# A change to a kernel

A Trainium2 kernel in Tile. Each change is traced through the code before it is run; then its result is given, and at the end why.

## The inputs

From the reference program:

~~~python
D_MODEL = 2048
BATCH = 1
SEQ = 512
DEPTH = 1
DEC_BATCH = 8
DEC_SEQ = 1
PAST_LEN = 4096
PAGE_SIZE = 128
HEAD_DIM = 64
N_HEADS = D_MODEL // HEAD_DIM
N_ATT_HEADS = N_HEADS // 2
N_RWKV_HEADS = N_HEADS - N_ATT_HEADS
D_ATT = N_ATT_HEADS * HEAD_DIM
D_RWKV = N_RWKV_HEADS * HEAD_DIM
QKV_COLS = 3 * D_ATT + 3 * D_RWKV
BRANCHES = ((128, 1), (512, 4), (2048, 16))
W_MAX = max(w for w, _ in BRANCHES)
BAND = 128
NUM_BUCKETS = 32
MAX_DISTANCE = W_MAX
ATT_SCALE = HEAD_DIM ** -0.5
D_FF = -(-8 * D_MODEL // (3 * 256)) * 256
D_DECAY_LORA = 64
D_AAA_LORA = 64
D_MV_LORA = 32
D_GATE_LORA = 160
RMS_EPS = 1e-6
GN_EPS = 64e-5
kernel_name = 'hymba_dilated_attn_rwkv7_adaln_step'
~~~

The reference program's inputs, by name, type and shape:

~~~text
x_prompt: float32 [1, 512, 2048]
x_sample: float32 [8, 1, 2048]
c_prompt: float32 [1, 2048]
c_sample: float32 [8, 2048]
cache_k: float32 [1, 8, 2048, 16, 64]
cache_v: float32 [1, 8, 2048, 16, 64]
state_wkv: float32 [1, 8, 16, 64, 64]
state_shift: float32 [1, 8, 2048]
rel_bias: float32 [32, 16]
ada_w: float32 [1, 2048, 12288]
ada_b: float32 [1, 12288]
norm1_g: float32 [1, 2048]
norm2_g: float32 [1, 2048]
w_in: float32 [1, 2048, 6144]
q_norm_g: float32 [1, 64]
k_norm_g: float32 [1, 64]
mu_wag: float32 [1, 3, 2048]
mu_rkv: float32 [1, 3, 1024]
decay_w0: float32 [1, 1024]
decay_w1: float32 [1, 2048, 64]
decay_w2: float32 [1, 64, 1024]
aaa_a0: float32 [1, 1024]
aaa_w1: float32 [1, 2048, 64]
aaa_w2: float32 [1, 64, 1024]
gate_w1: float32 [1, 2048, 160]
gate_w2: float32 [1, 160, 1024]
vres_mu: float32 [0, 2048]
vres_v0: float32 [0, 1024]
vres_w1: float32 [0, 2048, 32]
vres_w2: float32 [0, 32, 1024]
k_k: float32 [1, 1024]
k_a: float32 [1, 1024]
r_k: float32 [1, 16, 64]
lnx_g: float32 [1, 1024]
lnx_b: float32 [1, 1024]
w_out: float32 [1, 2048, 2048]
w_gu: float32 [1, 2048, 11264]
w_down: float32 [1, 5632, 2048]
~~~

## The kernel

This version passes the check below. Parts that the changes do not touch are left out, as marked.

~~~python
import math
import numpy as np
import concourse.bass as bass
import concourse.tile as tile
from concourse import mybir
F32 = mybir.dt.float32
F32R = mybir.dt.float32r
I32 = mybir.dt.int32
AF = mybir.ActivationFunctionType
ALU = mybir.AluOpType
AX = mybir.AxisListType
PSUM = bass.MemoryType.PSUM
DRAM = bass.MemoryType.DRAM
P = 128
D = 2048
KT = D // P
SEQ = 512
NB = 8
TOK = SEQ + NB
TOKS = TOK + NB
HT = TOK // 2
HS = TOKS // 2
NH = 16
NPR = 8
E = 64
DFF = 5632
FT = DFF // P
DRW = 1024
W_CACHE = 2048
NPOS = 321
POS = ((128, 1920, 1), (96, 1536, 4), (96, 0, 16))
C1 = -0.5 * math.exp(-0.5)
NEG = -1.0e30
RMS_EPS = 1e-6
GN_EPS = 64e-5
def _bucket(d):
    if d < 16:
        return d
    return min(31, 16 + int(math.log(d / 16) / math.log(2048 / 16) * 16))
def _mult(d):
    return int(d <= 128) + int(d % 4 == 0 and d <= 512) + int(d % 16 == 0 and d <= 2048)
def constants():
# ... lines 43 to 49 left out
    c[:, 384:512] = np.tile(np.concatenate([lt, le], 1), (2, 1))
    c[:, 512:640] = np.tile(np.concatenate([le, lt], 1), (2, 1))
    c[:, 640:768] = (np.arange(128) % 64) != 0
    m1 = (s // 32 == t // 32) & (s // 16 % 2 == 0) & (t // 16 % 2 == 1)
    c[:, 768:832] = np.tile(m1, (2, 1))
# ... lines 55 to 66 left out
def hymba_step(tc, a):
    nc = tc.nc
    ve, ac, gp, pe, sp = nc.vector, nc.scalar, nc.gpsimd, nc.tensor, nc.sync
# ... lines 70 to 74 left out
    def mm(out, lhsT, rhs, start=True, stop=True):
        pe.matmul(out, lhsT=lhsT, rhs=rhs, start=start, stop=stop)
# ... lines 77 to 79 left out
    def strassen(mkpool, sfx, ht, NX=8, RAW=2, HL=3, PC=2, PT=1, S4="ps", placed=None):
# ... lines 81 to 83 left out
        def psf(name, tag="ps"):
            return (psG if tag == "ps" else psF).tile([P, 512], F32, tag=tag, name=name, bufs=1)
        def pair_tile(name, tag="pc"):
            return (pt_ if tag == "pt" else tp).tile([P, 2, 2 * ht], F32, tag=tag, name=name, bufs=dict(pc=PC, pt=PT).get(tag, 1))
        def act_blocks(t, name):
            if placed:
                i = turn_[0] % NX
                x = xp[i].tile([P, 2, 7, ht], F32R, tag=f"x{i}", name=f"x7_{name}", bufs=1)
                turn_[0] += 1
            else:
                x = xp.tile([P, 2, 7, ht], F32R, tag="x7", name=f"x7_{name}", bufs=NX)
# ... lines 95 to 105 left out
        def columns(src):
            def load(raw, k, name):
                sp.dma_start(raw.rearrange("p (k m) c -> p k (m c)", k=2), src[k * P : (k + 2) * P, :].rearrange("(k p) m -> p k m", p=P))
            return load
        def product(load, kpairs, xs, name, hook=None):
            M = {m: psf(f"{name}{m}", m) for m in order}
            last = len(xs) - 1
            for i0 in range(0, len(xs), 2):
                nb = min(2, len(xs) - i0)
                tw = wf.tile([P, 2, 8, P], F32, tag="raw", name=f"{name}w{i0}", bufs=RAW)[:, :nb]
# ... lines 116 to 120 left out
                for j in range(nb):
                    i, x = i0 + j, xs[i0 + j]
                    w = wf.tile([P, 2, 7, P], F32R, tag="hl", name=f"{name}hl{i}", bufs=HL)
# ... lines 124 to 147 left out
    with ExitStack() as top:
        def pools(stack):
            return lambda name, bufs=1, **kw: stack.enter_context(tc.tile_pool(reuse_waits="tile", name=name, bufs=bufs, **kw))
        LEFT, RIGHT = "left", "right"
# ... lines 152 to 156 left out
        ident = cp.tile([P, P], F32, name="ident")
        ac.dma_start(ident, a["cst"][:, 0:128])
        bd = ep.tile([P, P], F32, name="bd")
        ac.dma_start(bd, a["cst"][:, 256:384])
        sel4 = ep.tile([P, 32], F32, name="sel4")
        ve.tensor_reduce(sel4, ident.rearrange("p (g e) -> p e g", g=4), axis=AX.X, op=ALU.add)
        def tr(out, in_, n=P):
            pe.transpose(out, in_=in_, identity=ident[:n, 0:n])
        def rsqrt(y, t, x):
            ve.tensor_scalar(y.bitcast(I32), x.bitcast(I32), 1, None, op0=ALU.logical_shift_right)
            ve.tensor_scalar(y.bitcast(I32), y.bitcast(I32), -1, 1597463007, op0=ALU.mult, op1=ALU.add)
            for _ in range(3):
                ve.tensor_mul(t, y, y)
                ve.scalar_tensor_tensor(t, in0=t, scalar=-0.5, in1=x, op0=ALU.mult, op1=ALU.mult)
                ve.scalar_tensor_tensor(y, in0=t, scalar=1.5, in1=y, op0=ALU.add, op1=ALU.mult)
        modT = cp.tile([P, 64, 9], F32, name="modT")
        modS = []
        vT = ep.tile([P, 256], F32, name="vT")
        n2g = cp.tile([P, KT], F32, name="n2g")
        adab = ep.tile([P, 96], F32, name="adab")
# ... lines 177 to 181 left out
        omr = ep.tile([P, 24], F32, name="omr")
        nkk = ep.tile([P, 8], F32, name="nkk")
        oka = ep.tile([P, 8], F32, name="oka")
        A1 = cp.tile([P, KT, 9], F32, name="A1")
        xsT = cp.tile([P, KT, NB], F32, name="xsT")
        mixs = cp.tile([P, KT, NB], F32, name="mixs")
        gs = ep.tile([P, NPR, NB], F32, name="gs")
        rnq = ep.tile([P, NPR, 4, 2], F32, name="rnq")
        ppl = ep.tile([P, NPR, 8], F32, name="ppl")
        c_st = ep.tile([P, KT, 32], F32, name="c_st")
        ones = cp.tile([P, P], F32, name="ones")
        def ada_steps(blk, raws, ptile, copy, split=8, per=1):
# ... lines 194 to 212 left out
        def ada_side(blk, split=KT):
            fill_raw = lambda name, k=0: wf.tile([P, 4, P], F32, tag="raw", name=f"raw_{name}", bufs=NRAW).rearrange("p a b -> p (a b)")
            return ada_steps(blk, fill_raw, psf, fill_raw, split)
        def step(gens):
            while gens:
                try:
                    next(gens[0])
                    return
                except StopIteration:
                    gens.pop(0)
        NRAW, NRAWF, NLW, NRA = 5, 5, 3, 2
        AQ = sp
        pha = mid.enter_context(ExitStack())
        tp, wf, xp, psF, psf, pair_tile, act_blocks, columns, product, combine = strassen(lambda name, **kw: pools(pha)(name, **{"side": RIGHT, **kw}), "a", HS, PC=3)
        pp_ = pools(pha)("par")
        omw = pp_.tile([P, 48], F32, name="omw")
        w0h = pp_.tile([P, 8], F32, name="w0h")
        a0h = pp_.tile([P, 8], F32, name="a0h")
        smp = pp_.tile([P, NPR, 5, NB], F32, name="smp")
        gqk = pp_.tile([P, 2], F32, name="gqk")
# ... lines 233 to 236 left out
        lacc = [la.tile([P, 2, 2 * HS], F32, name=f"lacc{g}") for g in range(2)]
        def lora_part(g, q, n):
            def load(raw, k, name):
                w = la.tile([P, 2, P], F32, tag="lw", name=f"lw_{name}", bufs=NLW)
# ... lines 241 to 252 left out
            M = product(load, kp_h[k2], x7[k2], f"l{g}_{q}")
# ... lines 254 to 257 left out
        with tc.tile_pool(reuse_waits="tile", name="start", bufs=1) as st:
            rows128 = lambda ap: bass.AP(tensor=ap.tensor, offset=0, ap=[[P, int(np.prod(ap.shape)) // P], [1, P]])
            modS.append(st.tile([P, 32, 9], F32, name="modS"))
            crow = st.tile([P, 2, P], F32, name="crow")
            sp.dma_start(crow[:, 0, :], rows128(a["c_sample"]))
            sp.dma_start(crow[:KT, 1, :], rows128(a["c_prompt"]))
            vrows = st.tile([P, 2, P], F32, name="vrows")
# ... lines 265 to 272 left out
            srow = st.tile([P, 2, P], F32, name="srow")
# ... lines 274 to 278 left out
            thc = st.tile([P, 9, KT], F32, name="thc")
# ... lines 280 to 285 left out
            XK = ((0, 7), (7, 14), (14, 16))
            xts = [xp.tile([P, 14 * HS], F32, tag="x7", name=f"xb{i}", bufs=8) for i in range(3)]
            spare = xts[2][:, 8 * P : 28 * P].rearrange("p (n c) -> p n c", c=4 * P)
            turn = [0]
            def raws(name, g):
                turn[0] += 1
                i = turn[0] % (5 + NRA)
                if i < 5:
                    return spare[:, i]
                return st.tile([P, 512], F32, tag="rawa", name=f"raw_{name}", bufs=NRA)
            def copies(name):
                return st.tile([P, 512], F32, tag="adac", name=f"raw_{name}", bufs=1)
            started = {}
            def ada(blk):
                g = started.pop(blk, None) or ada_steps(blk, raws, psf, copies)
                return next(g, None), started.setdefault(blk, g)
            ada(4)
            xbs = []
            ssq = st.tile([P, 6, 4], F32, name="ssq")
# ... lines 305 to 324 left out
            xsn = st.tile([P, KT, NB], F32, name="xsn")
            shT = st.tile([P, KT, NB], F32, name="shT")
            xsq = st.tile([P, P], F32, name="xsq")
            rs8 = st.tile([P, 3, NB], F32, name="rs8")
# ... lines 329 to 340 left out
            nsh = st.tile([P, KT + NB * KT], F32, name="nsh")
            hs4 = st.tile([P, KT, 2 * NB], F32, name="hs4")
            ve.tensor_copy(hs4[:, :, NB:], shT)
            def x_pair(k):
                i, xb = next((i, x) for i, x in enumerate(xbs) if XK[i][0] <= k < XK[i][1])
                t = pair_tile(f"h{k}", "pc")
                for j in range(2):
                    kk = k + j
                    i, xb = next((i, x) for i, x in enumerate(xbs) if XK[i][0] <= kk < XK[i][1])
                    pt = psf(f"px{kk}", ("M4", "M5", "M3", "M7")[kk % 4])
                    for b in range(4):
                        tr(pt[:, b * 128 : (b + 1) * 128], xb[:, b, (kk - XK[i][0]) * P : (kk - XK[i][0] + 1) * P])
                    ac.copy(t[:, j, :SEQ], pt)
                return t
# ... lines 355 to 379 left out
            nso = st.tile([P, 2, P], F32, name="nso")
# ... lines 381 to 393 left out
        mixd = [dr.tile([2, P, SEQ], F32, name=f"mixd{i}") for i in range(NPR)]
        wsd = dr.tile([5, NB, DRW], F32, name="wsd")
        BLK = E * E + E
        nds = [dr.tile([16, BLK], F32, name=f"nd{i}") for i in range(2)]
        xds = [dr.tile([2, 16, BLK], F32, name=f"xd{i}") for i in range(2)]
        lsd = dr.tile([NPR, 3, P, TOK], F32, name="lsd")
        sqd = dr.tile([3, NPR, NB, P], F32, name="sqd")
        prd = dr.tile([3, NPR, P, SEQ], F32, name="prd")
        rvd = dr.tile([NPR, P, SEQ], F32, name="rvd")
        abd = dr.tile([2, NPR, P, 2 * SEQ], F32, name="abd")
        bvd = dr.tile([NPR, P, SEQ], F32, name="bvd")
        pqd = dr.tile([3, NPR, P, SEQ], F32, name="pqd")
        tabd = dr.tile([NH, 640], F32, name="tabd")
        skew = dr.tile([NH, P, 640], F32, name="skew")
        hb = (slice(0, 64), slice(64, 128))
        OT, OR, OX = ve, ve, ve
        DQ, DB, DN = sp, ac, sp
        NW2 = 2
        NBIG, ADA, ADB, SD, SE, SF = 4, 8, 24, 2, 4, 2
        with tc.tile_pool(reuse_waits="tile", name="lora", bufs=1) as lp:
            def lt(name, n=TOK):
                return pair_tile(name)[:, 0, :n]
# ... lines 416 to 420 left out
            zdt = lambda name: lp.tile([P, TOK], F32R, name=name)
# ... lines 422 to 440 left out
            wst = wf.tile([P, 2, 8, P], F32, tag="raw", name="w32", bufs=2).rearrange("p x a c -> p (x a) c")
# ... lines 442 to 444 left out
            for i in range(2):
                k8 = slice(8 * i, 8 * i + 8)
                wm = wst[:, 4 + 4 * i : 8 + 4 * i].rearrange("p a (k m e) -> p (a k) m e", m=2, e=32)
                w4 = wf.tile([P, 2, 7, P], F32R, tag="hl", name=f"w4{i}", bufs=3).rearrange("p x a e -> p (x a) e")[:, :8]
# ... lines 449 to 454 left out
            sel = tp.tile([P, HS], F32, tag="m1", name="sel", bufs=1)[:, :192].rearrange("p (m i e) -> p m i e", m=2, i=3)
# ... lines 456 to 484 left out
            def w2_tile(name, srcs):
                raw = la.tile([P, 2, P], F32, tag="lw", name=f"w2r{name}", bufs=NLW).rearrange("p a b -> p (a b)")
                hi, lo = (lp.tile([P, 2 * P], F32R, tag=f"w2{x}", name=f"w2{x}{name}", bufs=NW2) for x in "hl")
                row = 0
                for x in srcs:
                    sp.dma_start(raw[row : row + x.shape[0]], x)
                    row += x.shape[0]
                ac.copy(hi[:row], raw[:row])
                return raw, hi, lo
# ... lines 494 to 536 left out
        with tc.tile_pool(reuse_waits="tile", name="pre", bufs=1) as ip:
            smask = ip.tile([P, P], F32, name="smask")
            ac.dma_start(smask, a["cst"][:, 640:768])
            big = lambda name: ip.tile([P, SEQ], F32, tag="big", name=name, bufs=NBIG)
            hf_ = lambda tag, name, w=256: ip.tile([P, w], F32, tag=tag, name=name, bufs=1)
# ... lines 542 to 563 left out
            def rwkv_pre(pr, hf):
# ... lines 565 to 583 left out
                rq = ip.tile([P, 4], F32, tag="prq", name=f"rq{pr}{hf}", bufs=2)
# ... lines 585 to 591 left out
                AR, BK = hf_("pAR", f"pAR{pr}{hf}", 512), hf_("pBK", f"pBK{pr}{hf}", 512)
# ... lines 593 to 613 left out
            def attn_in(q, j, c):
                pr0 = 2 * q
                if j < 2:
# ... lines 617 to 626 left out
                    st_ = ip.tile([P, 3, 2, 5, 2], F32, tag="ast", name=f"ast{q}{j}", bufs=2)
# ... lines 628 to 638 left out
                smq = ip.tile([NB, 256], F32, tag="smq", name=f"smq{q}{j}", bufs=1)
# ... lines 640 to 673 left out
            def sample_in():
                for p in range(0, NPR, 4):
                    pw = psf(f"pw{p}")
                    for i in range(4):
                        tr(pw[:40, i * P : (i + 1) * P], smp[:, p + i].rearrange("p s b -> p (s b)"))
                    smt = big(f"smt{p}")[:40]
                    ve.tensor_copy(smt, pw[:40])
                    DQ.dma_start(wsd[:, :, p * P : (p + 4) * P].rearrange("s b c -> (s b) c"), smt)
                    yield
            def bias_table():
                oh = pair_tile("oh", "ps").rearrange("p a t -> p (a t)")[:33, :640]
                DQ.dma_start(oh, a["oh"][:, :640])
                rb = ip.tile([33, NH], F32, name="rb0")
# ... lines 687 to 697 left out
            def side():
                count[0] += 1
                step(urgent)
                if count[0] % SD == 0:
                    step(lazy or idle)
# ... lines 703 to 716 left out
        with ExitStack() as wk_stack:
# ... lines 718 to 722 left out
            NPS, NPA, NPT, NPG, SP, SPL, PER = 1, 2, 2, 1, 1, 8, 4
            NAR, NGM, NDB, NX2, NAG, NMT = 4, 6, 5, 1, 2, 1
            R1, R2, R3, NI, NXI, NBT = 1, 0, 0, 2, 1, 2
            NTA, NTB, NTC, NZ, NL, NKV, NRA = 6, 5, 5, 6, 2, 3, 2
            psC = wk_stack.enter_context(tc.tile_pool(reuse_waits="tile", name="psC", bufs=1, space=PSUM, side=RIGHT))
            psB = wk_stack.enter_context(tc.tile_pool(reuse_waits="tile", name="psB", bufs=1, space=PSUM))
            ps = lambda name: psC.tile([P, 512], F32, tag="ps", name=name, bufs=NPS)
            psa = lambda name: psB.tile([P, 512], F32, tag="psa", name=name, bufs=NPA)
            pst = lambda name: psB.tile([P, 512], F32, tag="pst", name=name, bufs=NPT)
            pss_ = lambda name: psB.tile([P, 512], F32, tag="pss", name=name, bufs=1)
            pa = lambda name: psB.tile([P, 512], F32, tag="pa", name=name, bufs=NPG)
            psd_ = lambda name: psB.tile([P, 512], F32, tag="psd", name=name, bufs=1)
            psf_, psz, LT = pss_, ps, 0
            def tl(tag, bufs, w=TOKS, wk=wk):
                return lambda name, n=w: wk.tile([P, w], F32, tag=tag, name=name, bufs=bufs)[:, :n]
# ... lines 738 to 740 left out
            tsq, tao = tl("sq", 2, 256), tl("ao", 2, SEQ)
            tar, tbk, dg, dkv, dd = tl("ar", NAR, 1024, wl), tl("bk", 2, 1024, wi), tl("gm", NGM, 1024, wl), tl("kv", NKV, 1024), tl("db", NDB, 1024, wl)
            dbk = tl("dbk", NBT, 1024, wl) if R3 else dd
            ti = tl("i16", NI, 512, wi) if R1 else tb
# ... lines 745 to 749 left out
            def sm(name, shape, bufs=2, tag=None):
                return wk.tile(shape, F32, tag=tag or name, name=name, bufs=bufs)
            cst = wi.tile([P, 576], F32, name="cst")
            ac.dma_start(cst[:, :256], a["cst"][:, 384:640])
            ac.dma_start(cst[:, 256:], a["cst"][:, 768:])
            perm = wx.tile([P, P], F32, name="perm")
            ac.dma_start(perm, a["cst"][:, 128:256])
            gmask = cst[:, :256].rearrange("p (a b) -> p a b", a=2)
            m1 = cst[:, 256:320]
            eye16 = cst[:, 320:576]
            ohs = wk.tile([33, NPOS], F32, name="ohs")
            rbx = wk.tile([33, NPR, NB, 2], F32, name="rbx")
# ... lines 762 to 764 left out
            DB.dma_start(rb[:32, :], a["rel_bias"])
            ve.tensor_copy(rbx, rb.rearrange("p (r h) -> p r h", h=2).unsqueeze(2).to_broadcast([33, NPR, NB, 2]))
            todo = []
            raws = lambda name, g: wk.tile([P, PER, 512], F32, tag="rawa", name=f"raw_{name}", bufs=NRA)
            copies = lambda name: wk.tile([P, 512], F32, tag="adac", name=name, bufs=1)
            todo += [ada_steps(b, raws, psd_, copies, SPL, PER) for b in range(ADA, ADB)]
            def fill(n=1):
                for _ in range(n):
                    step(todo)
            late = []
            OK, OE, OA, OB, OW, OG = gp, gp, gp, gp, ve, ve
            eye2 = wi.tile([P, E], F32, name="eye2")
            ve.tensor_add(eye2, ident[:, 0:64], ident[:, 64:128])
            Sall = [wl.tile([P, 9, P], F32, name=f"Sall{i}") for i in range(2)]
            for x in Sall:
                gp.memset(x, 0.0)
            def rwkv_pair(pr):
                AR, BK, bv = tar(f"AR{pr}"), tbk(f"BK{pr}"), tbv(f"bv{pr}")
                sp.dma_start(BK, abd[1, pr])
                sp.dma_start(AR, abd[0, pr])
                ARv = AR.rearrange("p (b s t) -> p b s t", s=4, t=E)
                UV = dd(f"UV{pr}").rearrange("p (c h e) -> p c h e", h=2, e=E)
                UVf = UV.rearrange("p (b c) h e -> p b c (h e)", c=2)
                vsrc = rvd[pr].rearrange("p (b e) -> p b e", b=4)
                sp.dma_start(UVf[64:, :, 0, :], vsrc[:64])
                sp.dma_start(UVf[:64, :, 1, :], vsrc[64:])
                sp.dma_start(bv, bvd[pr])
                GM = [dg(f"GM{pr}{i}").rearrange("p (c b h t) -> p c b h t", b=2, c=2, h=2) for i in range(2)]
                for i in range(2):
                    for h in range(2):
                        rows = slice(h * 64, h * 64 + 64)
                        pg = pa(f"pg{pr}{i}{h}").rearrange("p (b c t) -> p c b t", b=2, c=2)
                        for b in range(2):
                            for c in range(2):
                                cc = slice((4 * i + 2 * b + c) * 128, (4 * i + 2 * b + c + 1) * 128)
                                mm(pg[:, c, b, :], BK[rows, cc], AR[rows, cc])
                        ve.tensor_tensor(GM[i][:, :, :, h], pg, gmask.unsqueeze(2).to_broadcast([P, 2, 2, P]), op=ALU.mult)
                def gm(b, c, h, rows, cols):
                    return GM[b // 2][rows, c, b % 2, h, cols]
                nd, xd = nds[pr % 2], xds[pr % 2]
                for c in range(2):
                    for i in range(2):
                        DN.dma_start(nd[c * 8 + 4 * i : c * 8 + 4 * i + 4, : E * E].rearrange("i (s t) -> s i t", t=E),
                                     GM[i].rearrange("p c b h t -> p c (b h) t")[hb[c], c, :, hb[c]])
                dap = lambda ap, x, o, dims: bass.AP(tensor=ap.tensor, offset=ap.offset + x * 16 * BLK + o, ap=dims)
                i16 = ti(f"i16{pr}", 512)[:64]
# ... lines 811 to 813 left out
                XI = xi.rearrange("p (x e) -> p x e", x=2)
                X = XI[:, 0, :].rearrange("p (s t) -> p s t", t=16)
# ... lines 816 to 819 left out
                for s in range(6, -1, -1):
                    n = 7 - s
                    tv = tmp[:, : 128].rearrange("p (m e) -> p m e", m=2)[:, :, : n * n].rearrange("p m (t s) -> p m t s", t=n)
                    ve.tensor_tensor(tv, I8[:, :, s, s + 1 : 8].unsqueeze(2).to_broadcast([64, 2, n, n]),
                                     X8[:, :, s + 1 : 8, s + 1 : 8].rearrange("p m s t -> p m t s"), op=ALU.mult)
                    ve.tensor_reduce(X8[:, :, s, s + 1 : 8], tv, axis=AX.X, op=ALU.add)
                t3 = tmp.rearrange("p (s t k) -> p s t k", s=8, t=8)
                sh8 = [64, 8, 8, 8]
                ve.tensor_tensor(t3, I16[:, 0:8, 8:16].unsqueeze(2).to_broadcast(sh8),
                                 X[:, 8:16, 8:16].rearrange("p k t -> p t k").unsqueeze(1).to_broadcast(sh8), op=ALU.mult)
                ex = XI[:, 1, 0:64].rearrange("p (s t) -> p s t", t=8)
                ve.tensor_reduce(ex, t3, axis=AX.X, op=ALU.add)
                ve.tensor_tensor(t3, X[:, 0:8, 0:8].unsqueeze(2).to_broadcast(sh8),
                                 ex.rearrange("p k t -> p t k").unsqueeze(1).to_broadcast(sh8), op=ALU.mult)
                ve.tensor_reduce(X[:, 0:8, 8:16], t3, axis=AX.X, op=ALU.add)
                ve.tensor_copy(XI[:, 1, :].rearrange("p (t s) -> p t s", s=16), X.rearrange("p s t -> p t s"))
                XX = [txx(f"XX{pr}{x}", 512).rearrange("p (i t) -> p i t", t=E) for x in range(2)]
                for x in range(2):
                    DN.dma_start(dap(xd, x, 0, [[16 * E + 16, 64], [E, 16], [1, 16]]), XI[:, x, :].rearrange("p (s t) -> p s t", t=16))
                for x in range(2):
                    for c in range(2):
                        DN.dma_start(XX[x][hb[c]], xd[x, c * 8 : c * 8 + 8, : E * E].rearrange("i (s t) -> s i t", t=E))
                E1 = tb(f"E1{pr}", 512).rearrange("p (b h t) -> p b h t", b=4, h=2)
                for c in range(2):
                    for i in range(2):
                        OE.tensor_tensor(E1[hb[c], 2 * i : 2 * i + 2], GM[i][hb[c], c, :, :, hb[c]],
                                         m1[hb[c]].unsqueeze(1).unsqueeze(1).to_broadcast([64, 2, 2, E]), op=ALU.mult)
                E1f = E1.rearrange("p b h t -> p (b h) t")
                pq = psa(f"pq{pr}").rearrange("p (i t) -> p i t", t=E)
                for c in range(2):
                    for i in range(8):
                        mm(pq[hb[c], i, :], E1f[hb[c], i, :], XX[1][hb[c], i, :])
                Q = tb(f"Q{pr}", 512).rearrange("p (i t) -> p i t", t=E)
                ac.copy(Q, pq)
                px = psa(f"px{pr}").rearrange("p (i t) -> p i t", t=E)
                pxt = psa(f"pxt{pr}").rearrange("p (i t) -> p i t", t=E)
                for c in range(2):
                    for i in range(8):
                        mm(px[hb[c], i, :], Q[hb[c], i, :], XX[0][hb[c], i, :])
                        mm(pxt[hb[c], i, :], XX[0][hb[c], i, :], Q[hb[c], i, :])
                X2 = wi.tile([P, 512], F32, tag="x2", name=f"X2{pr}", bufs=NX2).rearrange("p (i t) -> p i t", t=E)
                X2T = tb(f"X2T{pr}", 512).rearrange("p (i t) -> p i t", t=E)
                ve.tensor_add(X2, XX[0], px)
                ve.tensor_add(X2T, XX[1], pxt)
                pq2 = psa(f"pq2{pr}").rearrange("p (i t) -> p i t", i=8)
                for c in range(2):
                    top_, bot = slice(c * 64, c * 64 + 32), slice(c * 64 + 32, c * 64 + 64)
                    for i in range(8):
                        mm(pq2[bot, i, :32], gm(i // 2, c, i % 2, top_, slice(c * 64 + 32, c * 64 + 64)), X2T[top_, i, :32])
                Q2 = tq2(f"Q2{pr}", 256).rearrange("p (i t) -> p i t", i=8)
                px2 = psa(f"px2{pr}").rearrange("p (i t) -> p i t", i=8)
                for c in range(2):
                    top_, bot = slice(c * 64, c * 64 + 32), slice(c * 64 + 32, c * 64 + 64)
                    ac.copy(Q2[bot], pq2[bot, :, :32])
                    for i in range(8):
                        mm(px2[top_, i, :32], Q2[bot, i, :], X2[bot, i, 32:])
                    ve.tensor_copy(X2[top_, :, 32:], px2[top_, :, :32])
                BKt = dbk(f"BKt{pr}").rearrange("p (c e) -> p c e", c=8)
                for q in range(2):
                    pbk = psa(f"pbk{pr}{q}")
                    for c in range(4):
                        tr(pbk[:, c * 128 : (c + 1) * 128], BK[:, (4 * q + c) * 128 : (4 * q + c + 1) * 128])
                    ac.copy(BKt[:, 4 * q : 4 * q + 4, :], pbk.rearrange("p (c e) -> p c e", c=4))
                AG = wi.tile([P, 8, 2, E], F32, tag="ag", name=f"AG{pr}", bufs=NAG)
                pat = psa(f"pat{pr}")
                for c in range(2):
                    for b in range(4):
                        mm(pat[hb[c], b * 128 : (b + 1) * 128], ARv[:, b, 3 * c, :], ident)
                ac.copy(AG[:, :, 1, :], pat.rearrange("p (i e) -> p i e", e=E))
                pgv = psa(f"pgv{pr}")
                for c in range(2):
                    for i in range(8):
                        mm(pgv[hb[c], i * 64 : i * 64 + 64], gm(i // 2, c, i % 2, hb[1 - c], hb[c]), UV[hb[1 - c], i // 2 * 2 + c, i % 2, :])
                ac.copy(AG[:, :, 0, :], pgv.rearrange("p (i e) -> p i e", e=E))
                XA = txa(f"XA{pr}", 512).rearrange("p (b h e) -> p b h e", b=4, h=2)
                for q in range(2):
                    pu = psa(f"pu{pr}{q}").rearrange("p (b h x e) -> p b h x e", b=2, h=2, x=2)
                    for c in range(2):
                        for i in range(4):
                            mm(pu[hb[c], i // 2, i % 2], X2[hb[c], 4 * q + i, :], AG[hb[c], 4 * q + i])
                    for c in range(2):
                        ac.copy(UV[hb[c], 4 * q + c : 4 * q + 4 : 2], pu[hb[c], :, :, 0, :])
                    ac.copy(XA[:, 2 * q : 2 * q + 2], pu[:, :, :, 1, :])
                Mt = wl.tile([P, 4, 2, E], F32, tag="mt", name=f"Mt{pr}", bufs=NMT)
                for c in range(2):
                    pxa = psa(f"pxa{pr}{c}")
                    for i in range(8):
                        o_ = i // 2 * 64
                        mm(pxa[hb[i % 2], o_ : o_ + 64], AG[hb[c], i, 1, :], X2[hb[c], i, :])
                    for i in range(8):
                        b, h = i // 2, i % 2
                        o_ = 256 + b * 64
                        mm(pxa[hb[h], o_ : o_ + 64], XA[hb[c], b, h, :], BKt[hb[c], 2 * b + c, h * 64 : h * 64 + 64])
                    ac.copy(ARv[:, :, 3 * c, :], pxa[:, :256].rearrange("p (b t) -> p b t", b=4))
                    ve.tensor_tensor(Mt[:, :, c, :], pxa[:, 256:].rearrange("p (b t) -> p b t", b=4),
                                     eye2.unsqueeze(1).to_broadcast([P, 4, E]), op=ALU.add)
                return lambda: chain(pr, AR, Mt, UV, BKt, GM, gm, bv)
            def chain(pr, AR, Mt, UV, BKt, GM, gm, bv):
                S = Sall[pr % 2]
# ... lines 919 to 921 left out
                for ch in range(8):
                    for h in range(2):
                        mm(pc_[hb[h], ch, :], BKt[:, ch, h * 64 : h * 64 + 64], UV[:, ch, h, :], start=True, stop=(ch == 0))
                    if ch:
                        for h in range(2):
                            mm(pc_[hb[h], ch, :], Mt[hb[h], ch // 2, ch % 2, :], S[hb[h], ch, hb[h]], start=False, stop=True)
                    for h in range(2):
                        ac.activation(S[hb[h], ch + 1, hb[h]], pc_[hb[h], ch, :], AF.Copy, scale=ppl[hb[h], pr, ch : ch + 1])
                if LT == 1 and late:
                    late.pop()()
                Y = tcn(f"Y{pr}", 512).rearrange("p (b e) -> p b e", b=4)
                for q in range(2):
                    zy = psz(f"zy{pr}{q}").rearrange("p (c e) -> p c e", c=4)
                    for c in range(4):
                        if q or c:
                            mm(zy[:, c, :], AR[:, (4 * q + c) * 128 : (4 * q + c + 1) * 128], S[:, 4 * q + c, :])
                    for c in range(2):
                        n0 = 2 if q == 0 and c == 0 else 0
                        u = UV[hb[c], 4 * q + c + n0 : 4 * q + 4 : 2].rearrange("p b h e -> p b (h e)")
                        ve.tensor_add(u, u, zy[hb[c], c + n0 :: 2, :])
                    q2 = slice(2 * q, 2 * q + 2)
                    if q == 0:
                        gp.memset(Y[64:, 0], 0.0)
                    for c in range(2):
                        n0 = 1 if q == 0 and c == 0 else 0
                        ac.copy(Y[hb[1 - c], 2 * q + n0 : 2 * q + 2], zy[hb[1 - c], c + 2 * n0 :: 2, :])
                    z2 = psz(f"z2{pr}{q}").rearrange("p (b e) -> p b e", b=4)
                    for c in range(4):
                        b, R_ = 2 * q + c // 2, hb[1 - c % 2]
                        for h in range(2):
                            mm(z2[R_, c // 2, h * 64 : h * 64 + 64], gm(b, c % 2, h, slice(0, 128), R_), UV[:, 4 * q + c, h, :])
                    ve.tensor_add(Y[:, q2], Y[:, q2], z2[:, :2])
                if LT == 2 and late:
                    late.pop()()
                def finish():
                    pf = psf_(f"pf{pr}")
                    for h in range(2):
                        mm(pf[:64, h * 64 : h * 64 + 64], S[:, 8, hb[h]], ident[:, hb[h]])
                    so = wx.tile([64, P], F32, tag="so", name=f"so{pr}", bufs=1)
                    ve.tensor_copy(so, pf[:64, :128])
# ... lines 962 to 964 left out
                    st_ = wx.tile([P, 3, 8], F32, tag="gst", name=f"gst{pr}", bufs=2)
                    ve.tensor_reduce(st_[:, 0, :], Yg, axis=AX.X, op=ALU.add)
                    ve.tensor_scalar(st_[:, 0, :], st_[:, 0, :], 1.0 / E, None, op0=ALU.mult)
                    OG.tensor_tensor(Yg, Yg, st_[:, 0, :].unsqueeze(2).to_broadcast([P, 8, E]), op=ALU.subtract)
                    y2 = tcn(f"y2{pr}", 512).rearrange("p (i e) -> p i e", e=E)
                    ac.activation(y2, Yg, AF.Square)
                    ve.tensor_reduce(st_[:, 0, :], y2, axis=AX.X, op=ALU.add)
                    ve.tensor_scalar(st_[:, 0, :], st_[:, 0, :], 1.0 / E, GN_EPS, op0=ALU.mult, op1=ALU.add)
                    rsqrt(st_[:, 1, :], st_[:, 2, :], st_[:, 0, :])
                    OG.tensor_tensor(Yg, Yg, st_[:, 1, :].unsqueeze(2).to_broadcast([P, 8, E]), op=ALU.mult)
                    gg = tcn(f"gg{pr}", SEQ)
                    sp.dma_start(gg, lsd[pr, 2, :, :SEQ])
# ... lines 977 to 985 left out
            def rwkv_sample():
                T5 = tt("T5", 320).rearrange("p (j e) -> p j e", j=5)
                sp.dma_start(T5, wsd.rearrange("s b (h e) -> (b h) s e", e=E))
                ph = tt("ph", 320).rearrange("p (j e) -> p j e", j=5)
                for j, n in enumerate(("k_k", "k_a", "r_k", "lnx_g", "lnx_b")):
                    DB.dma_start(ph[:, j, :], bass.AP(tensor=a[n].tensor, offset=0, ap=[[0, NB], [E, NH], [1, E]]))
                r, k, v, w, aa = (T5[:, j, :] for j in range(5))
# ... lines 993 to 1009 left out
                for q in range(4):
                    qi = slice(16 * q, 16 * q + 16)
                    S = dkv(f"S{q}").rearrange("p (i j) -> p i j", j=E)
                    tm = dkv(f"tm{q}").rearrange("p (i j) -> p i j", j=E)
                    sa = sm("sa", [P, 16])
                    sp.dma_start(S, Sv[:, qi, :])
                    bj = lambda x: x.unsqueeze(1).to_broadcast([P, 16, E])
                    bi = lambda x: x.unsqueeze(2).to_broadcast([P, 16, E])
                    ve.tensor_tensor(tm, S, bj(a1), op=ALU.mult)
                    ve.tensor_reduce(sa, tm, axis=AX.X, op=ALU.add)
                    ve.tensor_tensor(S, S, bj(w), op=ALU.mult)
                    ve.tensor_tensor(tm, bi(sa), bj(b0), op=ALU.mult)
                    ve.tensor_tensor(S, S, tm, op=ALU.add)
                    gp.tensor_tensor(tm, bi(v[:, qi]), bj(kp), op=ALU.mult)
                    ve.tensor_tensor(S, S, tm, op=ALU.add)
                    DB.dma_start(So[:, qi, :], S)
                    ve.tensor_tensor(tm, S, bj(r), op=ALU.mult)
                    ve.tensor_reduce(y[:, qi], tm, axis=AX.X, op=ALU.add)
                ve.tensor_reduce(ss[:, 3:4], y, axis=AX.X, op=ALU.add)
                ve.tensor_scalar(ss[:, 3:4], ss[:, 3:4], 1.0 / E, None, op0=ALU.mult)
# ... lines 1030 to 1041 left out
                for h in range(2):
                    rows = slice(h * 64, h * 64 + 64)
                    ve.tensor_mul(mixs[rows, NPR:, :], pyv[rows, h], gs[rows])
            kc = a["cache_k"][0].rearrange("b w h e -> w b (h e)")
            vc = a["cache_v"][0].rearrange("b w h e -> w b (h e)")
            def attn_pair(pr):
                c0 = pr * P
                q, kn, vt_ = (tqk(f"{n}{pr}") for n in ("aq", "ak", "av"))
                for j, x in enumerate((q, kn, vt_)):
                    sp.dma_start(x, pqd[j, pr])
                vt_ = vt_.rearrange("p (b e) -> p b e", b=4)
                rn = rnq[:, pr]
                at = tao(f"at{pr}", SEQ)
                Ts = []
                for h in range(2):
                    T = wk.tile([P, 512], F32, tag="T", name=f"T{pr}{h}", bufs=2)
                    sp.dma_start(T, bass.AP(tensor=skew.tensor, offset=skew[2 * pr + h].offset + 127, ap=[[639, P], [1, 512]]))
                    Ts.append(T)
                zs, zts = {}, {}
                def scores(qi):
                    nk = 128 * (qi + 1)
                    for h in range(2):
                        hr = slice(h * 64, h * 64 + 64)
                        pz = pst(f"pz{pr}{h}{qi}")
                        mm(pz[:, :nk], q[hr, qi * 128 : (qi + 1) * 128], kn[hr, :nk])
                        z = tz(f"z{pr}{h}{qi}", nk)
                        ve.scalar_tensor_tensor(z, in0=pz[:, :nk], scalar=rn[:, qi, h : h + 1], in1=Ts[h][:, 384 - 128 * qi :],
                                                op0=ALU.mult, op1=ALU.add)
                        mx = sm("mx", [P, 3], 4)
                        ve.tensor_reduce(mx[:, 0:1], z, axis=AX.X, op=ALU.max, negate=True)
                        ac.activation(z, z, AF.Exp, bias=mx[:, 0:1], accum_out=mx[:, 1:2])
                        ve.reciprocal(mx[:, 2:3], mx[:, 1:2])
                        ac.activation(z, z, AF.Copy, scale=mx[:, 2:3])
                        zs[qi, h] = z
                def values(qi):
                    nk = 128 * (qi + 1)
                    for h in range(2):
                        pzt = pst(f"pzt{pr}{h}{qi}")
                        for j in range(qi + 1):
                            tr(pzt[:, j * 128 : (j + 1) * 128], zs[qi, h][:, j * 128 : (j + 1) * 128])
                        zt = tz(f"zt{pr}{h}{qi}", nk)
                        ac.copy(zt, pzt[:, :nk])
                        zts[qi, h] = zt
                    po = pst(f"po{pr}{qi}")
                    for h in range(2):
                        hr = slice(h * 64, h * 64 + 64)
                        for j in range(qi + 1):
                            mm(po[hr, :128], vt_[:, j, hr], zts[qi, h][:, j * 128 : (j + 1) * 128], start=(j == 0), stop=(j == qi))
                    ve.tensor_copy(at[:, qi * 128 : (qi + 1) * 128], po[:, :128])
                scores(0)
                scores(1)
# ... lines 1093 to 1100 left out
                DB.dma_start(qb, bass.AP(tensor=sqd.tensor, offset=sqd[0, pr].offset, ap=[[0, P], [1, 1024]]))
                def rows(src, j, i, name):
                    n, row0, step = POS[i]
                    t = dkv(name)
                    tv = t.rearrange("p (b e) -> p b e", b=NB)
                    sp.dma_start(tv[:n], src[row0 : row0 + (n - 1) * step + 1 : step, :, c0 : c0 + P])
                    if i == 2:
                        sp.dma_start(t[n : n + 1, :], sqd[j, pr].rearrange("b e -> (b e)").unsqueeze(0))
                        n += 1
                    return t, n
                lg = sm("lg", [P, 3, 16], 1)
                pz = pss_(f"pzs{pr}")
                o0 = 0
                for i in range(3):
                    K, n = rows(kc, 1, i, f"K{pr}{i}")
                    OK.tensor_mul(K[:n], K[:n], qb[:n])
                    ve.tensor_reduce(lg[:n, i, :], K[:n].rearrange("p (g e) -> p g e", e=E), axis=AX.X, op=ALU.add)
                    mm(pz[:16, o0 : o0 + n], lg[:n, i, :], ident[:n, 0:n], start=True, stop=False)
                    mm(pz[:16, o0 : o0 + n], rbx[:, pr].rearrange("p b h -> p (b h)"), ohs[:, o0 : o0 + n], start=False, stop=True)
                    o0 += n
                mx = sm("mxs", [16, 3], 1)
                z = tz(f"zs{pr}", NPOS)[:16]
                ve.tensor_reduce(mx[:, 0:1], pz[:16, :NPOS], axis=AX.X, op=ALU.max, negate=True)
                ac.activation(z, pz[:16, :NPOS], AF.Exp, bias=mx[:, 0:1], accum_out=mx[:, 1:2])
                ve.reciprocal(mx[:, 2:3], mx[:, 1:2])
                ve.tensor_scalar(z, z, mx[:, 2:3], None, op0=ALU.mult)
# ... lines 1127 to 1129 left out
                o0 = 0
                for i, n in enumerate((128, 96, 97)):
                    tr(pzt[:n, i * 16 : i * 16 + 16], z[:, o0 : o0 + n], 16)
                    ac.copy(pt_[:n, i, :16], pzt[:n, i * 16 : i * 16 + 16])
                    o0 += n
                pov = pss_(f"pov{pr}")
                for i in range(3):
                    V, n = rows(vc, 2, i, f"V{pr}{i}")
                    for j in range(4):
                        mm(pov[32 * j : 32 * j + 32, :256], pt_[:n, i, :], V[:n, j * 256 : j * 256 + 256],
# ... lines 1140 to 1149 left out
            HC, HR, HA, HF, HS_ = 3000, 0, 0, 0, 0
            def at_priority(n, f, *args):
                if not n:
                    return f(*args)
                with tc.high_priority(offset=n):
                    return f(*args)
            chains = [None] * NPR
            SEQ_ = "f2 r0 r1 c0 a0 f3 r2 c1 S a1 f3 r3 c2 a2 f3 r4 c3 a3 f3 r5 c4 a4 f3 r6 c5 a5 f3 r7 c6 a6 f3 c7 L a7 f3 f99"
# ... lines 1158 to 1174 left out
        tp, wf, xp, psF, psf, pair_tile, act_blocks, columns, product, combine = strassen(
            pool, "f", HT, placed=(wts_, xpool, tmp_, sB, pt_), PT=2, S4="pt")
        NRAW = NRAWF
        count = [0]
        rest = [[ada_side(b) for b in range(ADB, 20)], [ada_side(b, SF) for b in range(max(ADB, 20), 24)]]
        def fill_f(i):
            def hook():
                count[0] += 1
                if count[0] % SE == 0:
                    step(rest[i])
            return hook
        y = yp.tile([P, KT, TOK], F32, name="y")
# ... lines 1187 to 1193 left out
        ssum = sB.tile([P, TOK], F32, name="ssum")
        for u in range(KT // 2):
            M = product(columns(w_out[:, u * 256 : (u + 1) * 256]), kp_o, xs, f"o{u}", hook=fill_f(0))
# ... lines 1197 to 1222 left out
        po = psF.tile([P, 512], F32, tag="M1", name="n2", bufs=1)
# ... lines 1224 to 1226 left out
        rt = sB.tile([P, 3, 5], F32, name="rt")
# ... lines 1228 to 1233 left out
        rs2 = [psF.tile([P, 512], F32, tag=order[1 + i], name=f"rs2{i}", bufs=1) for i in range(2)]
# ... lines 1235 to 1254 left out
        actd = [dr.tile([P, 2, TOK], F32, name=f"actd{u}") for u in range(FT // 2)]
# ... lines 1256 to 1264 left out
        YD = 2
# ... lines 1266 to 1295 left out
        for i in range(4):
            pt = psF.tile([P, 512], F32, tag=order[i], name=f"pys{i}", bufs=1)
# ... lines 1298 to 1302 left out
_INS = ["x_prompt", "x_sample", "c_prompt", "c_sample", "cache_k", "cache_v", "state_wkv", "state_shift", "rel_bias",
# ... lines 1304 to 1306 left out
_OUTS = [("y_prompt", (1, 512, 2048)), ("y_sample", (8, 1, 2048)),
# ... lines 1308 to 1311 left out
def kernel(**inputs):
# ... lines 1313 to 1317 left out
    for name, x in [(n, inputs[n]) for n in _INS] + [("cst", cst), ("oh", oh)]:
        x = np.ascontiguousarray(x)
        arrays[f"in_{name}"] = x
        args[name] = nc.dram_tensor(f"in_{name}", x.shape, mybir.dt.from_np(x.dtype), kind="ExternalInput").ap()
    for name, shape in _OUTS:
        args[name] = nc.dram_tensor(f"out_{name}", shape, F32, kind="ExternalOutput").ap()
# ... lines 1324 to 1328 left out
~~~

## The check

Each version is built for the chip and then run in the instruction-level simulator with its race detector on. The run must end, and the outputs must be finite and agree with the reference within bounds. A version can fail by a data race, a semaphore race, a deadlock, NaN or inf, wrong values, a read of memory that it has not written, or a refusal by the build. The simulator fills memory that was never written with NaN and refuses most reads of bytes that still belong to an earlier tile. Tile gives a tile its slot at its first write; tiles of one tag take their slots in the order in which the code first writes them, while other ready work may be reordered; a deadlock over slots is found when the kernel is built.

## Change 1, to the kernel above

~~~diff
--- before.py
+++ after.py
@@ -791,14 +791,13 @@
                 sp.dma_start(bv, bvd[pr])
                 GM = [dg(f"GM{pr}{i}").rearrange("p (c b h t) -> p c b h t", b=2, c=2, h=2) for i in range(2)]
                 for i in range(2):
-                    for h in range(2):
-                        rows = slice(h * 64, h * 64 + 64)
-                        pg = pa(f"pg{pr}{i}{h}").rearrange("p (b c t) -> p c b t", b=2, c=2)
-                        for b in range(2):
-                            for c in range(2):
-                                cc = slice((4 * i + 2 * b + c) * 128, (4 * i + 2 * b + c + 1) * 128)
-                                mm(pg[:, c, b, :], BK[rows, cc], AR[rows, cc])
-                        ve.tensor_tensor(GM[i][:, :, :, h], pg, gmask.unsqueeze(2).to_broadcast([P, 2, 2, P]), op=ALU.mult)
+                    for b in range(2):
+                        pg = pa(f"pg{pr}{i}{b}").rearrange("p (c h t) -> p c h t", c=2, h=2)
+                        for c in range(2):
+                            cc = slice((4 * i + 2 * b + c) * 128, (4 * i + 2 * b + c + 1) * 128)
+                            for h in range(2):
+                                mm(pg[:, c, h, :], BK[hb[h], cc], AR[hb[h], cc])
+                        ve.tensor_tensor(GM[i][:, :, b], pg, gmask.unsqueeze(2).to_broadcast([P, 2, 2, P]), op=ALU.mult)
                 def gm(b, c, h, rows, cols):
                     return GM[b // 2][rows, c, b % 2, h, cols]
                 nd, xd = nds[pr % 2], xds[pr % 2]
@@ -846,33 +845,36 @@
                                          m1[hb[c]].unsqueeze(1).unsqueeze(1).to_broadcast([64, 2, 2, E]), op=ALU.mult)
                 E1f = E1.rearrange("p b h t -> p (b h) t")
                 pq = psa(f"pq{pr}").rearrange("p (i t) -> p i t", t=E)
-                for c in range(2):
-                    for i in range(8):
+                for i in range(8):
+                    for c in range(2):
                         mm(pq[hb[c], i, :], E1f[hb[c], i, :], XX[1][hb[c], i, :])
                 Q = tb(f"Q{pr}", 512).rearrange("p (i t) -> p i t", t=E)
                 ac.copy(Q, pq)
                 px = psa(f"px{pr}").rearrange("p (i t) -> p i t", t=E)
                 pxt = psa(f"pxt{pr}").rearrange("p (i t) -> p i t", t=E)
-                for c in range(2):
-                    for i in range(8):
+                for i in range(8):
+                    for c in range(2):
                         mm(px[hb[c], i, :], Q[hb[c], i, :], XX[0][hb[c], i, :])
+                for i in range(8):
+                    for c in range(2):
                         mm(pxt[hb[c], i, :], XX[0][hb[c], i, :], Q[hb[c], i, :])
                 X2 = wi.tile([P, 512], F32, tag="x2", name=f"X2{pr}", bufs=NX2).rearrange("p (i t) -> p i t", t=E)
                 X2T = tb(f"X2T{pr}", 512).rearrange("p (i t) -> p i t", t=E)
                 ve.tensor_add(X2, XX[0], px)
                 ve.tensor_add(X2T, XX[1], pxt)
                 pq2 = psa(f"pq2{pr}").rearrange("p (i t) -> p i t", i=8)
-                for c in range(2):
-                    top_, bot = slice(c * 64, c * 64 + 32), slice(c * 64 + 32, c * 64 + 64)
-                    for i in range(8):
-                        mm(pq2[bot, i, :32], gm(i // 2, c, i % 2, top_, slice(c * 64 + 32, c * 64 + 64)), X2T[top_, i, :32])
+                ht_ = [(slice(c * 64, c * 64 + 32), slice(c * 64 + 32, c * 64 + 64)) for c in range(2)]
+                for i in range(8):
+                    for c, (top_, bot) in enumerate(ht_):
+                        mm(pq2[bot, i, :32], gm(i // 2, c, i % 2, top_, bot), X2T[top_, i, :32])
                 Q2 = tq2(f"Q2{pr}", 256).rearrange("p (i t) -> p i t", i=8)
                 px2 = psa(f"px2{pr}").rearrange("p (i t) -> p i t", i=8)
-                for c in range(2):
-                    top_, bot = slice(c * 64, c * 64 + 32), slice(c * 64 + 32, c * 64 + 64)
+                for top_, bot in ht_:
                     ac.copy(Q2[bot], pq2[bot, :, :32])
-                    for i in range(8):
+                for i in range(8):
+                    for top_, bot in ht_:
                         mm(px2[top_, i, :32], Q2[bot, i, :], X2[bot, i, 32:])
+                for top_, bot in ht_:
                     ve.tensor_copy(X2[top_, :, 32:], px2[top_, :, :32])
                 BKt = dbk(f"BKt{pr}").rearrange("p (c e) -> p c e", c=8)
                 for q in range(2):
@@ -882,36 +884,38 @@
                     ac.copy(BKt[:, 4 * q : 4 * q + 4, :], pbk.rearrange("p (c e) -> p c e", c=4))
                 AG = wi.tile([P, 8, 2, E], F32, tag="ag", name=f"AG{pr}", bufs=NAG)
                 pat = psa(f"pat{pr}")
-                for c in range(2):
-                    for b in range(4):
+                for b in range(4):
+                    for c in range(2):
                         mm(pat[hb[c], b * 128 : (b + 1) * 128], ARv[:, b, 3 * c, :], ident)
                 ac.copy(AG[:, :, 1, :], pat.rearrange("p (i e) -> p i e", e=E))
                 pgv = psa(f"pgv{pr}")
-                for c in range(2):
-                    for i in range(8):
+                for i in range(8):
+                    for c in range(2):
                         mm(pgv[hb[c], i * 64 : i * 64 + 64], gm(i // 2, c, i % 2, hb[1 - c], hb[c]), UV[hb[1 - c], i // 2 * 2 + c, i % 2, :])
                 ac.copy(AG[:, :, 0, :], pgv.rearrange("p (i e) -> p i e", e=E))
                 XA = txa(f"XA{pr}", 512).rearrange("p (b h e) -> p b h e", b=4, h=2)
                 for q in range(2):
                     pu = psa(f"pu{pr}{q}").rearrange("p (b h x e) -> p b h x e", b=2, h=2, x=2)
-                    for c in range(2):
-                        for i in range(4):
+                    for i in range(4):
+                        for c in range(2):
                             mm(pu[hb[c], i // 2, i % 2], X2[hb[c], 4 * q + i, :], AG[hb[c], 4 * q + i])
                     for c in range(2):
                         ac.copy(UV[hb[c], 4 * q + c : 4 * q + 4 : 2], pu[hb[c], :, :, 0, :])
                     ac.copy(XA[:, 2 * q : 2 * q + 2], pu[:, :, :, 1, :])
                 Mt = wl.tile([P, 4, 2, E], F32, tag="mt", name=f"Mt{pr}", bufs=NMT)
+                pxa = [psa(f"pxa{pr}{c}") for c in range(2)]
+                for i in range(8):
+                    o_ = i // 2 * 64
+                    for c in range(2):
+                        mm(pxa[c][hb[i % 2], o_ : o_ + 64], AG[hb[c], i, 1, :], X2[hb[c], i, :])
+                for i in range(8):
+                    b, h = i // 2, i % 2
+                    o_ = 256 + b * 64
+                    for c in range(2):
+                        mm(pxa[c][hb[h], o_ : o_ + 64], XA[hb[c], b, h, :], BKt[hb[c], 2 * b + c, h * 64 : h * 64 + 64])
                 for c in range(2):
-                    pxa = psa(f"pxa{pr}{c}")
-                    for i in range(8):
-                        o_ = i // 2 * 64
-                        mm(pxa[hb[i % 2], o_ : o_ + 64], AG[hb[c], i, 1, :], X2[hb[c], i, :])
-                    for i in range(8):
-                        b, h = i // 2, i % 2
-                        o_ = 256 + b * 64
-                        mm(pxa[hb[h], o_ : o_ + 64], XA[hb[c], b, h, :], BKt[hb[c], 2 * b + c, h * 64 : h * 64 + 64])
-                    ac.copy(ARv[:, :, 3 * c, :], pxa[:, :256].rearrange("p (b t) -> p b t", b=4))
-                    ve.tensor_tensor(Mt[:, :, c, :], pxa[:, 256:].rearrange("p (b t) -> p b t", b=4),
+                    ac.copy(ARv[:, :, 3 * c, :], pxa[c][:, :256].rearrange("p (b t) -> p b t", b=4))
+                    ve.tensor_tensor(Mt[:, :, c, :], pxa[c][:, 256:].rearrange("p (b t) -> p b t", b=4),
                                      eye2.unsqueeze(1).to_broadcast([P, 4, E]), op=ALU.add)
                 return lambda: chain(pr, AR, Mt, UV, BKt, GM, gm, bv)
             def chain(pr, AR, Mt, UV, BKt, GM, gm, bv):
@@ -946,10 +950,10 @@
                         n0 = 1 if q == 0 and c == 0 else 0
                         ac.copy(Y[hb[1 - c], 2 * q + n0 : 2 * q + 2], zy[hb[1 - c], c + 2 * n0 :: 2, :])
                     z2 = psz(f"z2{pr}{q}").rearrange("p (b e) -> p b e", b=4)
-                    for c in range(4):
+                    for n in range(8):
+                        c, h = n // 4 * 2 + n % 2, n // 2 % 2
                         b, R_ = 2 * q + c // 2, hb[1 - c % 2]
-                        for h in range(2):
-                            mm(z2[R_, c // 2, h * 64 : h * 64 + 64], gm(b, c % 2, h, slice(0, 128), R_), UV[:, 4 * q + c, h, :])
+                        mm(z2[R_, c // 2, h * 64 : h * 64 + 64], gm(b, c % 2, h, slice(0, 128), R_), UV[:, 4 * q + c, h, :])
                     ve.tensor_add(Y[:, q2], Y[:, q2], z2[:, :2])
                 if LT == 2 and late:
                     late.pop()()
@@ -1060,12 +1064,12 @@
                 zs, zts = {}, {}
                 def scores(qi):
                     nk = 128 * (qi + 1)
+                    pzs = [pst(f"pz{pr}{h}{qi}") for h in range(2)]
                     for h in range(2):
-                        hr = slice(h * 64, h * 64 + 64)
-                        pz = pst(f"pz{pr}{h}{qi}")
-                        mm(pz[:, :nk], q[hr, qi * 128 : (qi + 1) * 128], kn[hr, :nk])
+                        mm(pzs[h][:, :nk], q[hb[h], qi * 128 : (qi + 1) * 128], kn[hb[h], :nk])
+                    for h in range(2):
                         z = tz(f"z{pr}{h}{qi}", nk)
-                        ve.scalar_tensor_tensor(z, in0=pz[:, :nk], scalar=rn[:, qi, h : h + 1], in1=Ts[h][:, 384 - 128 * qi :],
+                        ve.scalar_tensor_tensor(z, in0=pzs[h][:, :nk], scalar=rn[:, qi, h : h + 1], in1=Ts[h][:, 384 - 128 * qi :],
                                                 op0=ALU.mult, op1=ALU.add)
                         mx = sm("mx", [P, 3], 4)
                         ve.tensor_reduce(mx[:, 0:1], z, axis=AX.X, op=ALU.max, negate=True)
@@ -1083,10 +1087,9 @@
                         ac.copy(zt, pzt[:, :nk])
                         zts[qi, h] = zt
                     po = pst(f"po{pr}{qi}")
-                    for h in range(2):
-                        hr = slice(h * 64, h * 64 + 64)
-                        for j in range(qi + 1):
-                            mm(po[hr, :128], vt_[:, j, hr], zts[qi, h][:, j * 128 : (j + 1) * 128], start=(j == 0), stop=(j == qi))
+                    for j in range(qi + 1):
+                        for h in range(2):
+                            mm(po[hb[h], :128], vt_[:, j, hb[h]], zts[qi, h][:, j * 128 : (j + 1) * 128], start=(j == 0), stop=(j == qi))
                     ve.tensor_copy(at[:, qi * 128 : (qi + 1) * 128], po[:, :128])
                 scores(0)
                 scores(1)
~~~

### Trace

**Step 1. The hunks in order.**
- H1: `pg` (tag `pa`, `NPG = 1`, one PSUM bank) goes from one tile per (i, h), laid out `c b t`, to one per (i, b), laid out `c h t`. The matmuls read `BK[hb[h], cc]` and `AR[hb[h], cc]`; the evacuation writes `GM[i][:, :, b]`.
- H2: the `pq`, `px`, `pxt`, `pq2` and `px2` loops (tag `psa`, `NPA = 2`) put `c` innermost. The `Q2` copies move before all `px2` matmuls and the `X2` copies after them. New name `ht_`.
- H3: `pat`, `pgv` and `pu` put `c` innermost. `pxa` becomes a list of two live `psa` tiles.
- H4: the `z2` matmuls (tag `ps`) are reordered through `n`.
- H5: `scores` makes two `pst` tiles (`NPT = 2`) and writes both before the `z` work.
- H6: the two accumulation groups of `po` are interleaved, with `h` innermost.

**Step 2. H1, values.** `GM[i]` is `p c b h t`, so `GM[i][:, :, b]` is [128, 2, 2, 128] in (c, h, t), matching the new `pg`. The mask is indexed by `c` and broadcast over the third axis, now h.
- i=0, b=0: c=0 gives `cc` 0:128, c=1 gives 128:256.
- i=0, b=1: 256:384 and 384:512.
- i=1, b=1, c=1: (4+2+1)·128 = 896:1024.

All four (c, h) blocks are written before the `ve.tensor_tensor` reads them. The arithmetic is unchanged.

**Step 3. H1, bank and row tiles.** Can two of these matmuls write one bank and quadrant at once? Within one `pg` tile the PE issues:
1. `pg[:, 0, 0]`, columns 0:128, operands on partitions 0–63.
2. `pg[:, 0, 1]`, columns 128:256, operands on partitions 64–127.
3. `pg[:, 1, 0]`, columns 256:384, partitions 0–63.
4. `pg[:, 1, 1]`, columns 384:512, partitions 64–127.

`lhsT` is `BK[hb[h], cc]`, 64 × 128, so each output covers partitions 0–127, all four quadrants. The Trainium skill ("TensorE: Matmul & The Clock Gate") says the row tile comes from the operands' start partition. It also says matmuls on different row groups overlap, starting a few nanoseconds apart, and only start and finish in program order. Matmuls 1 and 2 are therefore row tiles 0 and 64, back to back.

The Trainium skill ("PSUM — Partial Sum Buffer") says different row tiles cannot use one bank at the same time and software must separate them. It records a collision error for two such writes into one bank × quadrant from four columns up, and warns that another address in the same bank × quadrant still collides. Here each write has 128 columns.

Does anything separate them? The columns are disjoint, so no data dependency joins matmuls 1 and 2. Tile gives two TensorE instructions into one bank queue order only. The inputs `BK` and `AR` are complete after their single DMAs, so matmul 2 has no wait of its own.

The removed lines `pg = pa(f"pg{pr}{i}{h}")` and `rows = slice(h * 64, h * 64 + 64)` gave each row tile its own tile. With one slot, the h=1 tile waited for the `ve.tensor_tensor` of h=0, which waited for all h=0 matmuls. That chain is gone. Two row tiles now write the same bank and quadrants unordered, in every `pg` tile from `pg000` on.

**Step 4. H2, `pq`, `px`, `pxt`.** For c=0 the operands and output sit on partitions 0–63; for c=1, on 64–127. Neighbours now alternate row tile but write quadrants 0–1 and 2–3 respectively. The measured case for two TensorE writes is one bank × quadrant, so these pairs fall outside it; the broader whole-bank wording leaves them as a lesser exposure. Slots: `pq` is freed by `ac.copy(Q, pq)`, which `px` needs anyway. `px` and `pxt` take the two slots, and their readers `tensor_add(X2, ...)` and `tensor_add(X2T, ...)` need no third. Every `mm` has `start=True, stop=True`, so no sum is open.

**Step 5. H2, `pq2` and `px2`.** `bot` equals the old `slice(c * 64 + 32, c * 64 + 64)`: 32:64 and 96:128. `pq2[bot]` for both halves is written before `ac.copy(Q2[bot], ...)`. The `px2` matmuls read `X2[bot, i, 32:]`, while the copies write `X2[top_, :, 32:]` on partitions 0:32 and 64:96. Disjoint partitions mean the moved copies alter no operand. `pq2` and `px2` together fill the two slots.

**Step 6. H3, `pat`, `pgv`, `pu`.** `pat` uses `ARv[:, ...]` on all 128 partitions, one row tile. `pgv` maps rows `hb[1 - c]` to output `hb[c]`, and `pu` maps `hb[c]` to `hb[c]`. Each output half has one row tile only, as in step 4.

**Step 7. H3, `pxa`.** i=0 writes `pxa[0][0:64, 0:64]` from rows 0–63 and `pxa[1][0:64, 0:64]` from rows 64–127. Each row tile keeps its own live tile, so each has its own bank. i=7 of the first loop ends at column 256 and i=7 of the second covers 256+192 = 448:512.
- Slots: `pxa[0]` and `pxa[1]` need the slots of `pu{pr}0` and `pu{pr}1`, which are freed by ScalarE copies that depend on no `pxa`.
- The only `psa` calls printed are in `rwkv_pair`, and first writes follow code order, so no cycle forms.
- `ARv[:, :, 3 * c, :]` was last read by `pat`, and the `pxa` matmuls do not read it.

**Step 8. H4.** n=0 gives (c, h) = (0,0); n=1 (1,0); n=2 (0,1); n=3 (1,1); n=4 (2,0); n=7 (3,1). All eight pairs appear once. Operands span `slice(0, 128)`, a single row tile, and each matmul is self-contained.

**Step 9. H5.** `pzs[0]` and `pzs[1]` take both `pst` slots, one bank per row tile. Each is freed by its `scalar_tensor_tensor`, which needs a `tz` slot for `z`. The `z` tiles are first written in the same order as before. The definition of `tz` and the order of `scores` and `values` calls are left out. On the printed lines, `values` frees earlier `pst` tiles through `ac.copy(zt, ...)` and the copy into `at`, neither of which waits on a later `pz`.

**Step 10. H6.** Does the second `start` wipe the first group? At j=0, h=0 clears the bits of quadrants 0–1 and h=1 clears those of quadrants 2–3. At j=1, h=0 adds onto partitions 0–63, whose bits are still set; j=3 at qi=3 closes both groups. The PSUM page already cited makes groups in different quadrants independent. Operands use all 128 partitions.

**Step 11. Weighing.** Shapes, slots and space are legal on the printed lines, so the build should succeed, and every value is computed as before. The fault of step 3 is structural and comes first in `rwkv_pair(0)`: adjacent matmuls from row tiles 0 and 64 write one `pg` bank on all quadrants with no wait between them. The alternating halves of steps 4 and 6 come later and rank below it. The forecast is a PSUM bank conflict reported by the race detector at the second matmul into `pg000`.

Verdict before the run: it fails with a data race (chance of passing: 14 in 100).

### Result

The version failed with a data race.

~~~text
PsumBankConflict: PSUM bank conflict (core 0): PE WRITE(pg000_9192) and the earlier PE WRITE(pg000_9192) both use PSUM bank 1, partitions 0-31, and nothing orders them: the earlier instruction is PE instruction #5121 and engine PE is only synchronized with PE instructions through #5116. PSUM collision: two Tensor Engine matmuls from different row tiles (stationary operands at SBUF partitions 0 and 64, tiling mode 64x128) write the same PSUM bank quadrant (partitions 0-127 and 0-127) without ordering. The PE array runs different row tiles of one tiling mode concurrently; on trn2 this is NRT error 1004 (PSUM_COLLISION) at 4 or more fp32 columns per matmul and silently wrong sums at 1-2 columns.
Prior Instruction I-9193 :  PE Matmult wait:S[DMAHW3_49]>=1264 out=[dt.float32@pg000_9192_set:[[512, 128], [1, 128]]] in=[dt.float32@AR0_9181_set:[[1024, 64], [1, 128]], dt.float32@BK0_9182_set:[[1024, 64], [1, 128]]] start_tensor_calc=True stop_tensor_calc=True tile_size=(64, 128) tile_position=(0, 0) 
Current Instruction I-9194 :  PE Matmult out=[dt.float32@pg000_9192_set+128:[[512, 128], [1, 128]]] in=[dt.float32@AR0_9181_set+65536:[[1024, 64], [1, 128]], dt.float32@BK0_9182_set+65536:[[1024, 64], [1, 128]]] start_tensor_calc=True stop_tensor_calc=True tile_size=(64, 128) tile_position=(64, 0) 
~~~

## Trying a fix

Step 3 found this fault: I-9193 and I-9194 are the h=0 and h=1 matmuls into `pg000`, at SBUF partitions 0 and 64, columns 0 and 128 of PSUM bank 1. The repair must give each row tile its own bank while `h` stays innermost.

~~~diff
--- before.py
+++ after.py
@@ -792,11 +792,12 @@
                 GM = [dg(f"GM{pr}{i}").rearrange("p (c b h t) -> p c b h t", b=2, c=2, h=2) for i in range(2)]
                 for i in range(2):
+                    pg = [f(f"pg{pr}{i}{h}").rearrange("p (b c t) -> p c b t", b=2, c=2) for h, f in enumerate((pa, psa))]
                     for b in range(2):
-                        pg = pa(f"pg{pr}{i}{b}").rearrange("p (c h t) -> p c h t", c=2, h=2)
                         for c in range(2):
                             cc = slice((4 * i + 2 * b + c) * 128, (4 * i + 2 * b + c + 1) * 128)
                             for h in range(2):
-                                mm(pg[:, c, h, :], BK[hb[h], cc], AR[hb[h], cc])
-                        ve.tensor_tensor(GM[i][:, :, b], pg, gmask.unsqueeze(2).to_broadcast([P, 2, 2, P]), op=ALU.mult)
+                                mm(pg[h][:, c, b, :], BK[hb[h], cc], AR[hb[h], cc])
+                    for h in range(2):
+                        ve.tensor_tensor(GM[i][:, :, :, h], pg[h], gmask.unsqueeze(2).to_broadcast([P, 2, 2, P]), op=ALU.mult)
                 def gm(b, c, h, rows, cols):
                     return GM[b // 2][rows, c, b % 2, h, cols]
~~~

The h=0 matmuls now write a `pa` tile and the h=1 matmuls a `psa` tile, so neighbouring row tiles use different banks, and no bank is added. The new risk is slot order: `pg` h=1 joins the two `psa` slots behind the previous pair's `pxa`, whose release rests on `Mt` and an earlier chain. Code order shows no cycle. The alternating halves of steps 4 to 6 keep separate quadrants, so a second fault is unlikely. Chance of passing: 83 in 100.

The patched version passed the check.

The run confirms that one bank per row tile clears the conflict and that the slot order holds; the patched version was not run on a chip. The patch cures the fault and gives up the early `GM` write per `b` and one free `psa` slot. "must give each row tile its own bank" is too strong: an ordering wait would do too. For this check, no other printed place needs mending.

## Why change 1 failed

The deciding rule is in the Trainium skill ("PSUM — Partial Sum Buffer"): different row tiles may run at once, so software has to order their writes to one bank and quadrant. Before the change, one slot (`NPG = 1`) and the `ve.tensor_tensor` that emptied it supplied that order. A chip would be harmed too: at 128 fp32 columns, that page gives error 1004 (not run on a chip).

The trace in hindsight. Step 3 decided it, and it holds: it read the lost one-slot chain from the diff.

The patched version keeps the alternating halves of steps 4 to 6, so the checker accepts different row tiles on different quadrants of one bank; the chip case is not run. Step 9 rested on the left-out `tz` definition and call order, and step 7 on the printed `psa` calls. The patched version was built and ran to the end, which settles both slot doubts for it. The try's "Code order shows no cycle" also rested on left-out lines, among them those that run `SEQ_`; the same run settles that.

To carry over. When a loop reordering makes matmuls from different row tiles adjacent, as with operands on partitions 0–63 and 64–127 here, list the bank and output quadrants of each. If two row tiles of one tiling mode share both, disjoint columns do not protect them, and each row tile needs its own live PSUM tile, or there must be a wait or an explicit drain between them (the check also accepts separate quadrants).
